# A change to a kernel

A Trainium2 kernel in raw Bass. Each change is traced through the code before it is run; then its result is given, and at the end why.

## The inputs

From the reference program:

~~~python
D_MODEL = 1024
BATCH = 1
SEQ = 512
DEPTH = 1
DEC_BATCH = 8
DEC_SEQ = 1
PAST_LEN = 4096
PAGE_SIZE = 128
PLE_DIM = 256
N_HEADS = 16
QK_NOPE = 64
QK_ROPE = 32
V_HEAD = 64
Q_LORA = 384
KV_LORA = 256
ROPE_THETA = 10000.0
ATTN_SCALE = (QK_NOPE + QK_ROPE) ** -0.5
Q_BLOCK = 128
C_CONV = 512
CONV_WIDTH = 31
CONV_STATE = CONV_WIDTH - 1
N_GROUPS = 4
EXPERTS_PER_GROUP = 8
N_EXPERTS = N_GROUPS * EXPERTS_PER_GROUP
TOP_K = 2
D_EXPERT = 256
MOE_BLOCK = 128
DN_ALPHA = (2 * DEPTH) ** 0.25
DN_BETA = (8 * DEPTH) ** -0.25
LN_EPS = 1e-5
RMS_EPS = 1e-6
NEG_INF = -1e30
OFF_KV = Q_LORA
OFF_KR = OFF_KV + KV_LORA
OFF_CONV = OFF_KR + QK_ROPE
OFF_GA = OFF_CONV + 2 * C_CONV
OFF_GB = OFF_GA + D_MODEL
D_IN = OFF_GB + D_MODEL
IN_OFFSETS = (OFF_KV, OFF_KR, OFF_CONV, OFF_GA, OFF_GB)
kernel_name = "hybrid_conv_mla_hiermoe_deepnorm_step"
~~~

The reference program's inputs, by name, type and shape:

~~~text
x_prompt: float32 [1, 512, 1024]
x_sample: float32 [8, 1, 1024]
cache_ckv: float32 [1, 320, 128, 256]
cache_krope: float32 [1, 320, 128, 32]
state_conv: float32 [1, 8, 30, 512]
page_table: int32 [8, 32]
p_prompt: float32 [1, 1, 512, 256]
p_sample: float32 [1, 8, 1, 256]
w_in: float32 [1, 1024, 3744]
q_norm_g: float32 [1, 384]
w_uq: float32 [1, 384, 1536]
kv_norm_g: float32 [1, 256]
w_uk: float32 [1, 256, 16, 64]
w_uv: float32 [1, 256, 16, 64]
w_o_attn: float32 [1, 1024, 1024]
w_dw: float32 [1, 31, 512]
b_dw: float32 [1, 512]
conv_ln_g: float32 [1, 512]
conv_ln_b: float32 [1, 512]
w_pw2: float32 [1, 512, 1024]
w_out: float32 [1, 1024, 1024]
ln1_g: float32 [1, 1024]
ln1_b: float32 [1, 1024]
w_group: float32 [1, 1024, 4]
w_router: float32 [1, 1024, 32]
w_gate: float32 [1, 32, 1024, 256]
w_up: float32 [1, 32, 1024, 256]
w_down: float32 [1, 32, 256, 1024]
ln2_g: float32 [1, 1024]
ln2_b: float32 [1, 1024]
w_ple_gate: float32 [1, 1024, 1024]
w_ple_proj: float32 [1, 256, 1024]
ple_norm_g: float32 [1, 1024]
~~~

## The kernel

This version passes the check below. Parts that the changes do not touch are left out, as marked.

~~~python
from contextlib import ExitStack
import numpy as np
import concourse.bass as bass
from concourse import mybir
F32 = mybir.dt.float32
I32 = mybir.dt.int32
U32 = mybir.dt.uint32
ALU = mybir.AluOpType
ACT = mybir.ActivationFunctionType
AX = mybir.AxisListType
P = 128
D = 1024
NPR = 512
NS = 8
T = NPR + NS
TH = T // 2
KD = D // P
QL, KVL, ROPE, NOPE, VH = 384, 256, 32, 64, 64
KQ, KKV = QL // P, KVL // P
HEADS = 16
PAIRS = HEADS // 2
CC = 512
KC = CC // P
CW = 31
NA = KKV + 1 + KQ + 2 * KC
B_CKV, B_KR, B_CQ, B_CA, B_CB = 0, KKV, KKV + 1, KKV + 1 + KQ, KKV + 1 + KQ + KC
PAIRW = KQ * P + 2 * KKV * P
# ... lines 28 to 34 stand in the diff
CAP = 64
EPAIRS = NEXP // 2
# ... lines 37 to 93 left out
assert len(K_STEP) == len(T_STEP) == STEPS and len(V_STEP) == STEPS - 1
TAPS_AT, TAPS_END = 2 * AT["a", B_CKV], 2 * AT["cs", 0] - 2
TAPS_LESS = {("ks", 0): 0.2, ("gb", 0): 0.7, ("gb", 1): 0.1, ("kv", 0): 0.0, **{("gb", j): 0.6 for j in range(2, 8)}}
TAPS_PART = [TAPS_LESS.get(UNITS[q // 2], 1.0) for q in range(TAPS_AT, TAPS_END)]
X_AT = [0, 1, 3, 5, KD]
WARM = 3
LAST_AT = [0, 512, 896, D]
N_INI = 8
N_NRM = 4 + 5 + 3
CONV_STEPS = KC * CW
LN_STEPS, FD = 10, 7
R_EARLY = 39
R_EXP, R_EXP2, R_RANK, R_IDX, R_IDS, R_STEPS = 43, 48, 51, 74, 78, 92
# ... lines 107 to 109 left out
SCALE = float((NOPE + ROPE) ** -0.5)
ALPHA = float(2.0 ** 0.25)
PRODUCTS = ["m1", "m6", "m2", "m7", "m5", "m4", "m3"]
# ... lines 113 to 163 left out
VQG, VKG, VBD, VLG, VLB, VDW = 0, 3, 5, 9, 13, 17
# ... lines 165 to 172 left out
A_HT = 12480
# ... lines 174 to 176 left out
A_ACC = A_EXS + KC * NS * CW
# ... lines 178 to 180 left out
A_QS = A_SQ + 5 * T
A_QN = A_QS + 512
# ... lines 183 to 201 stand in the diff
A_KT = A_QT + 8 * NPR
A_V = A_KT + 4 * NPR
# ... lines 204 to 207 left out
assert A_PT + 2 * 2048 <= A_END1
# ... lines 209 to 270 left out
def decoder_layer(nc, a, o):
    ctx = ExitStack()
    with ctx:
        def sb(name, shape, dt=F32):
            return ctx.enter_context(nc.sbuf_tensor(name, shape, dt))
# ... lines 276 to 278 left out
        ps = ctx.enter_context(nc.psum_tensor("ps", [P, 8, 512], F32))
        def at(off, n):
            return arena[:, off:off + n]
# ... lines 282 to 285 left out
        ident, ones, utri, maskw = con[:, CI:CI + P], con[:, C1:C1 + P], con[:, CU:CU + P], con[:, CM:CM + 512]
        xT = at(A_XT, KD * T).rearrange("p (k t) -> p k t", k=KD)
        hT = at(A_HT, NA * T).rearrange("p (b t) -> p b t", b=NA)
# ... lines 289 to 306 left out
        ukt = at(A_UKT, 8 * KVL).rearrange("p (i n) -> p i n", i=8)
        qs = at(A_QS, 512)
# ... lines 309 to 323 stand in the diff
        decay = sb("decay", [P, STEPS])
        rsd = sb("rsd", [P, STEPS])
        lsum = sb("lsum", [P, STEPS])
        fin = sb("fin", [P, 20])
        ckvs = at(A_TMP, KVL)[0:NS]
        krs = sb("krs", [32, NS])
        pw = at(A_PAIR, 2 * PAIRW).rearrange("p (s n) -> p s n", s=2)
        wr = at(A_ROPEW, 2 * ROPEW).rearrange("p (s n) -> p s n", s=2)
        qT = at(A_QT, 8 * NPR).rearrange("p (s x t) -> p s x t", s=4, x=2)
        kT = at(A_KT, 4 * NPR).rearrange("p (s x t) -> p s x t", s=2, x=2)
        vv = at(A_V, 2 * NPR).rearrange("p (s j v) -> p s j v", s=2, j=4)
# ... lines 335 to 338 left out
        mx = sb("mx", [P, 2, 4])
# ... lines 340 to 389 left out
        two, upto, before, place, far, near, shift = (route(32) for _ in range(7))
# ... lines 391 to 439 left out
        s_ini = sem("s_ini")
# ... lines 441 to 457 left out
        s_qd = sem("s_qd")
        s_kv = [sem("s_kva"), sem("s_kvb")]
        s_kvp = [sem("s_kvpa"), sem("s_kvpb")]
        s_ks = sem("s_ks")
        s_st = sem("s_st")
# ... lines 463 to 466 left out
        s_td2 = sem("s_td2")
        s_vs = sem("s_vs")
        s_oa = sem("s_oa")
        s_cs = sem("s_cs")
        s_cse = sem("s_cse")
        s_new = sem("s_new")
        s_fin = sem("s_fin")
# ... lines 474 to 496 left out
        s_olt = sem("s_olt")
# ... lines 498 to 565 left out
                self.yd = sem(n + "yd")
        m = Moe("m_")
# ... lines 568 to 573 stand in the diff
                    ready(k)
                for j in range(4):
                    y = nc.tensor.matmul(ps[32 * j:32 * j + NS, bank, 0:D // 4], rows(k),
# ... lines 577 to 586 left out
        def _(sp):
# ... lines 588 to 599 left out
            numbers = [sp.alloc_register(f"sp_page{j}") for j in range(SPN)]
            def step_pages(n):
                sp.load(numbers, pages[0:1, STEPS * n:STEPS * n + SPN])
                for j in range(SPN):
# ... lines 604 to 609 stand in the diff
            step_pages(1)
            for n in range(2, STEPS):
                if n == 8:
# ... lines 613 to 616 left out
                    sp.dma_start(o["ckv"], hT[:, B_CKV:B_CKV + KKV, :]).then_inc(s_out, 16)
                    sp.dma_start(o["krope"], hT[64:96, B_KR, :]).then_inc(s_out, 16)
# ... lines 619 to 639 left out
            sp.wait_ge(s_fin, 1)
# ... lines 641 to 653 left out
            sp.dma_start(x1[0:NS, 4], a["x"][NPR:T]).then_inc(s_xl, 16)
# ... lines 655 to 785 left out
        def _(pe):
            mm = nc.tensor.matmul
            tr = nc.tensor.transpose
# ... lines 789 to 911 left out
            def query_latent():
                pe.wait_ge(s_qa, 3)
                pe.wait_ge(s_qd, 1)
# ... lines 915 to 921 left out
            def latent_turn():
                pe.wait_ge(s_qa, 4)
                for i in range(4):
                    for c in range(KKV):
                        y = tr(ps[:, 4 + i // 2, KVL * (i % 2) + c * P:KVL * (i % 2) + (c + 1) * P],
                               qlt[:, i * KVL + c * P:i * KVL + (c + 1) * P], ident)
                y.then_inc(s_q4, 1)
# ... lines 929 to 948 stand in the diff
                pe.wait_ge(s_ep, n + 1)
                if n == 0:
# ... lines 951 to 957 stand in the diff
                s = n % 2
                pe.wait_ge(s_td2, n + 1)
                if n == 0:
                    pe.wait_ge(s_qa, 3)
# ... lines 962 to 971 stand in the diff
                mm(ps[:, 7, 0:256], qn.rearrange("p i t -> p (i t)")[:, 0:P], qn.rearrange("p i t -> p (i t)"), start=True, stop=True)
# ... lines 973 to 1026 left out
            def scores(p, s, x):
# ... lines 1028 to 1030 left out
                    pe.wait_ge(s_kout, 2 * p + 2)
                pe.wait_ge(s_rout, 2 * hh + 2)
# ... lines 1033 to 1039 stand in the diff
                    for i in tiles:
                        c0 = P if i == 2 else 0
                        y = mm(ps[:, bank, c0:c0 + (i + 1) * P], qT[:, p % 4, x, i * P:(i + 1) * P],
                               kT[:, s, x, 0:(i + 1) * P], start=True, stop=True)
                    y.then_inc(s_s, 1)
            def turn(p, s, x):
                hh = 2 * p + x
                for bank, tiles in ((5, (0, 2)), (7, (1,)), (6, (3,))):
                    pe.wait_ge(s_pr, 4 * hh + {5: 2, 7: 3, 6: 4}[bank])
# ... lines 1049 to 1058 stand in the diff
                        pe.wait_ge(s_ta, 2 * hh)
                        if x == 0:
                            pe.wait_ge(s_ot, p)
                    for i in tiles:
                        c0 = P if i == 2 else 0
                        for j in range(i + 1):
                            y = tr(ps[:, bank, c0 + j * P:c0 + (j + 1) * P],
# ... lines 1066 to 1075 left out
            def own_turn():
                pe.wait_ge(s_nrm, N_NRM)
                unit_out(NU - 2)
                for c in range(KKV):
                    y = tr(ps[0:NS, 2, c * P:(c + 1) * P], hT[:, B_CKV + c, NPR:T], ident)
                y.then_inc(s_cs, 1)
            def own_scores(r):
# ... lines 1083 to 1094 stand in the diff
                           start=True, stop=True)
                y.then_inc(s_cs, 1)
# ... lines 1097 to 1116 stand in the diff
                pe.wait_ge(s_ot, hi)
                if lo == 0:
# ... lines 1119 to 1131 left out
            gen_k(0, 0)
            own_scores(1)
# ... lines 1134 to 1139 stand in the diff
                scores(p, s, 0)
                if p == 0:
# ... lines 1142 to 1167 left out
            def second_block():
                pe.wait_ge(s_wo[1][0], 16)
                pe.wait_ge(s_mx, 4 * HEADS)
# ... lines 1171 to 1174 left out
            def block_pair(i):
                q0, n = 2 * ((i + 1) % 2), i // 2 + 1 + (i % 2)
                wa, wc = wo[q0], wo[q0 + 1]
                def product(name, left, right):
                    bank, at_n = product_bank(i, name), PRODUCTS.index(name)
                    if i == 0 and bank < 4:
                        pe.wait_ge(s_bt, SUM["b0" if bank < 2 else "b1"])
# ... lines 1182 to 1412 left out
            for u, t in enumerate(ORDER2):
# ... lines 1414 to 1418 left out
                if u == 1:
                    narrow(6, lambda k: fbT[:, 1, k, 0:NS], lambda k: plg[k]).then_inc(s_h, 1)
# ... lines 1421 to 1446 left out
        def _(act):
# ... lines 1448 to 1450 left out
            def soft_step(n):
                g = n % 8
                act.wait_ge(s_st, 2 * n + 2)
                if g > 0:
# ... lines 1455 to 1467 stand in the diff
            block_in(1)
            act.wait_ge(s_x[2], 16)
            for b in range(2, 4):
                block_in(b)
            for i in range(NU):
                kind, j = UNITS[i]
                pair = ps[:, banks_of(i):banks_of(i) + 2, 0:TH]
                if i in PAIRED:
# ... lines 1476 to 1479 left out
                    av(half_out(i, 0, 0), ps[:, paired_bank(p, 0), 0:TH], ACT.Copy).then_inc(s_m1, 1)
                if 2 * i == QSUMS:
                    act.wait_ge(s_ss, 1)
                    av(tmph[:, 2], ps[:, 4:6, 0:TH], ACT.Sqrt, bias=eps[:, 0:1], scale=1.0 / QL).then_inc(s_rt, 1)
                if 2 * i == QHEADS:
                    act.wait_ge(s_q1, 1)
                    av(qs, ps[:, 6, :], ACT.Copy).then_inc(s_qa, 1)
                if 2 * i == QLATENT:
                    act.wait_ge(s_q4, 1)
                    av(qlt, ps[:, 4:6, :].rearrange("p a n -> p (a n)"), ACT.Copy).then_inc(s_qa, 1)
# ... lines 1490 to 1504 left out
                elif kind == "a":
                    if j == B_CQ:
                        act.wait_ge(s_ini, N_INI)
                    av(hTh[:, j], pair, ACT.Sigmoid if j >= B_CB else ACT.Copy).then_inc(s_ua, 1)
                elif kind in ("kr", "kv"):
                    av(hTh[:, B_KR], pair, ACT.Copy).then_inc(s_ua, 1)
                elif kind == "ks":
                    av(tmph[:, 1], pair, ACT.Sqrt, bias=eps[:, 0:1], scale=1.0 / KVL).then_inc(s_ua, 1)
                elif kind == "gb":
                    if j == 0:
                        act.wait_ge(s_gl, 2 * KC)
                    av(sigBh[:, j], pair, ACT.Copy).then_inc(s_ua, 1)
                elif kind == "ga":
# ... lines 1518 to 1520 left out
                    av(mixh[:, j], pair, ACT.Copy).then_inc(s_ua, 1)
                elif kind == "cs" and j == 1:
                    av(tmph[:, 1], pair, ACT.Sqrt, bias=eps[:, 1:2], scale=1.0 / CC).then_inc(s_ua, 1)
# ... lines 1524 to 1526 left out
                if 2 * i + 1 == QTURN:
                    act.wait_ge(s_q2, 1)
                    q4 = ps[0:64, 7, :].rearrange("p (i j t) -> p j i t", i=4, j=4)
                    for half in range(2):
                        av(qn[64 * half:64 * half + 64, :, 0:NS].rearrange("p (j i) t -> p j i t", j=2),
                           q4[:, 2 * half:2 * half + 2, :, 24:32], ACT.Copy).then_inc(s_qa, 1)
                if kind == "kv":
                    act.wait_ge(s_ua, TAKEN_ACT[i])
                    av(tmp[64:128, 0], hT[0:64, B_KR], ACT.Copy).then_inc(s_rt, 1)
# ... lines 1536 to 1556 left out
                if (kind, j) == ("cs", 1):
                    for c in range(KC):
                        act.wait_ge(s_ln, 6 + c)
                        av(aT[:, c], aT[:, c], ACT.Silu, bias=vec[:, VLB + c:VLB + c + 1],
                           scale=vec[:, VLG + c:VLG + c + 1]).then_inc(s_sqc, 1)
            def out_n(p):
                act.wait_ge(s_gn, p + 1)
                for x in range(2):
                    av(qT[0:64, p % 4, x], ps[64 * x:64 * x + 64, 0, :], ACT.Copy).then_inc(s_nout, 1)
            def out_k(p, s):
                act.wait_ge(s_gk, p + 1)
                for x in range(2):
                    av(kT[0:64, s, x], ps[64 * x:64 * x + 64, 1, :], ACT.Copy).then_inc(s_kout, 1)
            def soft(p, x):
                hh = 2 * p + x
                for n, i in enumerate((0, 2, 1, 3)):
                    act.wait_ge(s_mx, 4 * hh + n + 1)
                    nc.scalar.mul(nb[:, x, i:i + 1], mx[:, x, i:i + 1], -SCALE).then_inc(s_nb, 1)
                    act.wait_ge(s_nb, 4 * hh + n + 1)
                    q = prob[:, x, POFF[i]:POFF[i] + (i + 1) * P]
                    av(q, q, ACT.Exp, bias=nb[:, x, i:i + 1], scale=SCALE, accum_out=rs[:, x, i:i + 1]).then_inc(s_ex, 1)
            def out_p(p, x):
# ... lines 1579 to 1581 left out
                for n, (bank, i) in enumerate(((7, 1), (6, 3))):
                    act.wait_ge(s_tp, 3 * hh + n + 2)
                    av(pT[:, x, 0:i + 1, i * P:(i + 1) * P], ps[:, bank, 0:(i + 1) * P].rearrange("p (j q) -> p j q", q=P),
                       ACT.Copy).then_inc(s_ta, 1)
            def out_o(p):
                act.wait_ge(s_o, p + 1)
# ... lines 1588 to 1594 stand in the diff
            for p in range(PAIRS):
                q = 1 - p % 2
# ... lines 1597 to 1601 left out
                if p == 0:
                    act.wait_ge(s_os, 1)
                    av(oT[:, :, NPR:T], ps[:, 5, 0:PAIRS * NS].rearrange("p (k b) -> p k b", k=PAIRS),
                       ACT.Copy).then_inc(s_ose, 1)
# ... lines 1606 to 1615 left out
            for i in range(3):
# ... lines 1617 to 1619 left out
                av(m1s, ps[:, product_bank(i, "m1"), 0:TH], ACT.Copy).then_inc(s_m1, 1)
            def x1_out(u):
# ... lines 1622 to 1625 left out
                for h in range(2):
                    av(x1T[:, 4 * h:4 * h + 4, 0:n], ps[:, 4 + h, :].rearrange("p (k n) -> p k n", k=4)[:, :, 0:n],
                       ACT.Copy).then_inc(s_fe, 1)
            def x1_out_last():
                act.wait_ge(s_fx, TILES)
                act.wait_ge(s_fl, 2 * (TILES - 1) - 1)
                for k in range(4):
                    av(x1T[:, k], ps[:, 4, k * P:(k + 1) * P], ACT.Identity, bias=vec[:, VL1B + k:VL1B + k + 1],
                       scale=vec[:, VL1G + k:VL1G + k + 1]).then_inc(s_fe, 1)
            def logits_out(u):
                n = ROWS[ORDER[u]]
                act.wait_ge(s_fl, 2 * u + 1)
                av(lT[:, 0:n], ps[:, 6 + u % 2, 0:n], ACT.Copy).then_inc(s_fe, 1)
            act.wait_ge(s_f, 1)
            for j in range(4):
                av(parts[0:NS, j * D // 4:(j + 1) * D // 4], ps[32 * j:32 * j + NS, 1, 0:D // 4], ACT.Copy).then_inc(s_fc, 1)
            for u, t in enumerate(ORDER):
                n = ROWS[t]
                act.wait_ge(s_fd, FD * u + 4)
                av(rstd[0:n, 0:1], mv[0:n, 1:2], ACT.Sqrt, bias=eps[0:n, 1:2]).then_inc(s_fa, 1)
# ... lines 1646 to 1704 left out
            def turned(u):
                n = ROWS[ORDER2[u]]
                if u == 0:
                    for k in range(KD):
                        act.wait_ge(s_ht, 1 + k // 4)
                        av(fbT[:, 0, k], ps[:, 4 + k // 4, (k % 4) * P:(k % 4 + 1) * P], ACT.Identity,
                           bias=vec[:, VL2B + k:VL2B + k + 1], scale=vec[:, VL2G + k:VL2G + k + 1]).then_inc(s_hc, 1)
# ... lines 1712 to 1728 left out
            def squares(u):
# ... lines 1730 to 1733 left out
                av(rms[0:n, 1:2], rms[0:n, 0:1], ACT.Sqrt, bias=eps[0:n, 0:1], scale=1.0 / D).then_inc(s_hs, 1)
# ... lines 1735 to 1763 left out
            av(rms[:, 1:2], rms[:, 0:1], ACT.Sqrt, bias=eps[:, 0:1], scale=1.0 / D).then_inc(s_hs, 1)
        @block.vector
        def _(dve):
            v = nc.vector
            v.memset(qn, 0.0).then_inc(s_ini, 1)
            v.memset(eps[:, 0:1], RMS_EPS).then_inc(s_ini, 1)
            v.memset(eps[:, 1:2], LN_EPS).then_inc(s_ini, 1)
            v.memset(eps[:, 2:3], LN_EPS / ALPHA ** 2).then_inc(s_ini, 1)
            v.memset(ext[:, :, 0:CW - 1], 0.0).then_inc(s_ini, 1)
            v.memset(qlat, 0.0).then_inc(s_ini, 1)
            v.memset(qrz, 0.0).then_inc(s_ini, 1)
            v.memset(fin[:], 0.0).then_inc(s_ini, 1)
            dve.wait_ge(s_ini, N_INI)
            def glu():
                dve.wait_ge(s_bt, SUM[f"c12p.{PAIRS_OF - 1}"])
                for c in range(KC):
                    dve.wait_ge(s_ua, TAKEN_ACT[AT["a", B_CB + c]])
                    v.tensor_tensor(ext[:, c, CW - 1:CW - 1 + NPR], hT[:, B_CA + c, 0:NPR], hT[:, B_CB + c, 0:NPR],
                                    ALU.mult).then_inc(s_gl, 1)
                    v.tensor_tensor(exs[:, c, :, CW - 1], hT[:, B_CA + c, NPR:T], hT[:, B_CB + c, NPR:T],
                                    ALU.mult).then_inc(s_gl, 1)
            def conv_s(chunks_of):
                e3 = exw.rearrange("p (b w) -> p b w", b=NS)
                for c in chunks_of:
# ... lines 1788 to 1793 left out
                    v.tensor_reduce(aT[:, c, NPR:T], e3, AX.X, ALU.add).then_inc(s_sc, 1)
# ... lines 1795 to 1797 left out
            def taps(lo, hi):
                for m in range(lo, hi):
# ... lines 1800 to 1806 left out
                        y = v.scalar_tensor_tensor(out=aT[:, c, 0:NPR], in0=win, scalar=wt, in1=aT[:, c, 0:NPR],
                                                   op0=ALU.mult, op1=ALU.add)
# ... lines 1809 to 1815 stand in the diff
                else:
                    v.tensor_scalar(negm[:, n:n + 1], peak[:, n:n + 1], -SCALE, negm[:, n - 1:n], ALU.mult,
                                    ALU.min).then_inc(s_st, 1)
            def turned(n):
                dve.wait_ge(s_ep, n + 1)
                if n % 8 == 0:
                    v.tensor_copy(lsum[:, n:n + 1], rsd[:, n:n + 1]).then_inc(s_ls, 1)
                else:
                    dve.wait_ge(s_dc, n - n // 8)
                    dve.wait_ge(s_ls, n)
                    v.scalar_tensor_tensor(out=lsum[:, n:n + 1], in0=lsum[:, n - 1:n], scalar=decay[:, n:n + 1],
                                           in1=rsd[:, n:n + 1], op0=ALU.mult, op1=ALU.add).then_inc(s_ls, 1)
            def summed(n):
# ... lines 1829 to 1840 stand in the diff
                if q in T_STEP:
# ... lines 1842 to 1921 left out
            for i in range(NU):
# ... lines 1923 to 1931 left out
                if (kind, j) == ("a", B_CQ + 2):
# ... lines 1933 to 1936 left out
                    v.reciprocal(tmp[:, 2], tmp[:, 2]).then_inc(s_nrm, 1)
# ... lines 1938 to 1942 left out
                if 2 * i + 1 == QTURN:
                    dve.wait_ge(s_q2, 1)
                    v.tensor_scalar(qr[64:128].rearrange("p (i j b) -> p i j b", i=4, j=4),
                                    ps[64:128, 7, :].rearrange("p (i j t) -> p i j t", i=4, j=4)[:, :, :, 24:32],
                                    con[64:128, CRQ:CRQ + 1], None, ALU.mult).then_inc(s_qd, 1)
# ... lines 1948 to 1954 stand in the diff
                if 2 * i + 1 == QLTURN:
# ... lines 1956 to 1963 stand in the diff
                        dve.wait_ge(s_sig, 3 + j // 4)
                    dve.wait_ge(s_pu, PU[i])
                    v.tensor_tensor(mixh[:, j], pair, mixh[:, j], ALU.mult).then_inc(s_ud, 1)
                elif (kind, j) == ("cs", 0):
# ... lines 1968 to 1981 left out
                if (kind, j) == ("ks", 0):
                    dve.wait_ge(s_rt, 2)
                    kr, sw = hT[:, B_KR], tmp[:, 0]
                    v.tensor_tensor(sw[64:96], sw[64:96], rsg[64:96], ALU.mult).then_inc(s_nrm, 1)
                    v.tensor_tensor(sw[96:128], sw[96:128], rsin[96:128], ALU.mult).then_inc(s_nrm, 1)
                    v.tensor_tensor(kr[64:96], kr[64:96], rcos[64:96], ALU.mult).then_inc(s_nrm, 1)
                    v.tensor_tensor(kr[96:128], kr[96:128], rsg[96:128], ALU.mult).then_inc(s_nrm, 1)
                    dve.wait_ge(s_nrm, 8)
                    v.tensor_tensor(kr[64:128], kr[64:128], sw[64:128], ALU.add).then_inc(s_nrm, 1)
                if (kind, j) == ("gb", 1):
# ... lines 1992 to 1994 left out
                    v.reciprocal(tmp[:, 1], tmp[:, 1]).then_inc(s_nrm, 1)
# ... lines 1996 to 2013 left out
                if (kind, j) == ("cs", 1):
                    dve.wait_ge(s_ua, TAKEN_ACT[i])
                    v.reciprocal(tmp[:, 2], tmp[:, 1]).then_inc(s_ln, 1)
# ... lines 2017 to 2019 left out
            def out_r(g, heads):
                dve.wait_ge(s_gr, g + 1)
                for hd in heads:
                    rows, p = slice(32 * hd, 32 * hd + 32), 2 * g + hd // 2
                    for r0, table in ((64, rcos), (96, rsin)):
                        v.tensor_tensor(qT[r0:r0 + 32, p % 4, hd % 2], ps[rows, 1, :], table[rows, 0:NPR],
                                        ALU.mult).then_inc(s_rout, 1)
# ... lines 2027 to 2029 left out
            def masks(p, x):
# ... lines 2031 to 2033 left out
                for n, i in enumerate((0, 2, 1, 3)):
                    dve.wait_ge(s_s, 3 * hh + (1, 1, 2, 3)[n])
                    dve.sem_inc(s_own, 1)
                    bank, c0 = (2, 3, 2, 4)[i], P if i == 2 else 0
# ... lines 2038 to 2040 left out
            def scale(p, x):
                hh = 2 * p + x
                for n, i in enumerate((0, 2, 1, 3)):
                    dve.wait_ge(s_ex, 4 * hh + n + 1)
                    v.reciprocal(rr[:, x, i:i + 1], rs[:, x, i:i + 1]).then_inc(s_rc, 1)
# ... lines 2046 to 2048 left out
            def out_p(p, x):
# ... lines 2050 to 2052 left out
                dve.wait_ge(s_tp, 3 * hh + 1)
                for i in (0, 2):
# ... lines 2055 to 2103 stand in the diff
                if p + 1 < PAIRS and p % 2 == 1:
                    out_r(p // 2 + 1, range(4))
# ... lines 2106 to 2481 left out
            def last(u):
# ... lines 2483 to 2488 left out
                v.reciprocal(rms[0:n, 2:3], rms[0:n, 1:2]).then_inc(s_hb, 1)
# ... lines 2490 to 2513 left out
            for h in range(3):
# ... lines 2515 to 2519 left out
                if h == 2:
                    v.tensor_tensor_reduce(sqf[:, part], q, q, 1.0, 0.0, ALU.mult, ALU.add, rms[:, 5:6]).then_inc(s_hs, 1)
                    dve.wait_ge(s_hs, 2 * TILES + 1)
                    v.tensor_reduce(rms[:, 0:1], rms[:, 3:6], AX.X, ALU.add).then_inc(s_hb, 1)
# ... lines 2524 to 2526 left out
            v.reciprocal(rms[:, 2:3], rms[:, 1:2]).then_inc(s_hb, 1)
# ... lines 2528 to 2535 left out
        def _(pool):
            gp = nc.gpsimd
            numbers = [pool.alloc_register(f"pool_page{j}") for j in range(STEPS - SPN)]
            def step_pages(n):
                pool.load(numbers, pages[0:1, STEPS * n + SPN:STEPS * (n + 1)])
                for j in range(STEPS - SPN):
# ... lines 2542 to 2547 stand in the diff
            step_pages(1)
            for n in range(2, STEPS):
                pool.wait_ge(s_vs, n - 1)
                step_pages(n)
            pool.wait_ge(s_vs, STEPS - 1)
            pool.wait_ge(s_nrm, N_NRM)
            for s in range(2):
                for x in range(2):
                    gp.tensor_copy(kT[64:128, s, x], hT[64:128, B_KR, 0:NPR]).then_inc(s_kf, 1)
# ... lines 2557 to 2592 left out
            def extra(p, s, i):
                pool.wait_ge(m.xt, p + 1)
                gp.tensor_copy(idc[:, s:s + 1], idx[:, bass.ds(p + 2, 1)]).then_inc(m.ic, 1)
                gp.tensor_copy(idc[:, 2 + s:3 + s], idy[:, bass.ds(p, 1)]).then_inc(m.ic, 1)
                gp.tensor_copy(idc[:, 4:5], idx[:, bass.ds(p, 1)]).then_inc(m.ic, 1)
# ... lines 2598 to 2655 left out
def laid_out(i):
# ... lines 2657 to 2660 left out
    kr = w_in[:, o_kr:o_kr + ROPE]
# ... lines 2662 to 2682 left out
    state = np.zeros((P, KC, NS, CW), np.float32)
    state[..., :CW - 1] = i["state_conv"][0].transpose(2, 0, 1).reshape(KC, P, NS, CW - 1).transpose(1, 0, 2, 3)
    ex = np.concatenate([i["w_gate"][0], i["w_up"][0]], -1).reshape(NEXP, KD, P, 2 * DE).transpose(0, 2, 1, 3)
    dn = i["w_down"][0].reshape(NEXP, 2, P, D).transpose(0, 2, 1, 3)
    con, rope = constants()
    rows = np.stack([i[n][0] for n in ("ln1_g", "ln1_b", "ln2_g", "ln2_b", "ple_norm_g")])
# ... lines 2689 to 2695 stand in the diff
        "w_out": chunks(i["w_out"][0]),
# ... lines 2697 to 2703 stand in the diff
    }
    return {n: np.ascontiguousarray(v) for n, v in out.items()}
OUTS = {"y": (T, D), "ckv": (P, KKV, T), "krope": (ROPE, T), "conv_p": (P, KC, CW - 1), "conv_s": (P, KC, NS, CW)}
def kernel(**inputs):
# ... lines 2708 to 2716 left out
    y, ckv, kr, cp, cs = (r[f"out_{n}"] for n in ("y", "ckv", "krope", "conv_p", "conv_s"))
    ckv = ckv.transpose(2, 1, 0).reshape(T, KVL)
    kr = kr.T
# ... lines 2720 to 2724 left out
~~~

## The check

Each version is built for the chip and then run in the instruction-level simulator with its race detector on. The run must end, and the outputs must be finite and agree with the reference within bounds. A version can fail by a data race, a semaphore race, a deadlock, NaN or inf, wrong values, a read of memory that it has not written, or a refusal by the build. The simulator fills memory that was never written with NaN and refuses most reads of bytes that still belong to an earlier tile.

## Change 1, to the kernel above

~~~diff
--- before.py
+++ after.py
@@ -28,7 +28,8 @@
 ROPEW = KQ * P
 PAGE, NPAGES = 128, 32
 NPOOL = 5 * NS * NPAGES // 4
-REC = 2 * P + P // 4 + KVL
+REC = 2 * P + KVL
+SIDES, HH = 2, 16
 STEPS = 16
 SPN = 10
 NEXP, NGRP, EPG, DE = 32, 4, 8, 256
@@ -183,19 +184,22 @@
 A_QR = A_QN + 256
 A_W1R = A_OT
 A_QLAT = A_R5
-A_QRZ = A_QLAT + KKV * NS * 32
-A_O = A_QRZ + 4 * NS * 32
+A_QRZ = A_QLAT + SIDES * KKV * NS * 32
+A_O = A_QRZ + 2 * NS * 32
 A_OLAT = A_O + 2 * KVL
 A_OLT = A_OLAT + 2 * KVL
 A_RQ = A_OLT + 512
 A_RC = A_RQ + T
 A_RS = A_RC + T
 A_P = A_RS + T
+A_SWAP = A_P + 512
 A_PTS = A_P + 1024
+A_O2 = A_PTS + 512
 A_KV = A_PTS + 1024
 A_WUQ = A_KV + STEPS * REC
 A_UKT = A_WUQ + KQ * 2048
-A_END1 = A_KV + 2 * STEPS * REC
+A_KR = A_KV + 2 * STEPS * REC
+A_END1 = A_KR + 2 * 4 * P
 assert A_QR + P <= A_OT and A_W1R + 4 * 1024 <= A_XT and A_UKT + 2048 <= A_END1
 A_PAIR = A_XT
 A_QT = A_KV
@@ -309,15 +313,16 @@
         qn = at(A_QN, 256).rearrange("p (i t) -> p i t", i=8)
         qr = at(A_QR, P)
         qlt = at(A_P, 1024)
-        qlat = at(A_QLAT, KKV * NS * 32).rearrange("p (c b h) -> p c b h", c=KKV, b=NS)
-        qrz = at(A_QRZ, 4 * NS * 32).rearrange("p (j b h) -> p j b h", j=4, b=NS)
+        qlat = at(A_QLAT, SIDES * KKV * NS * 32).rearrange("p (c x b h) -> p c x b h", c=KKV, x=SIDES, b=NS)
+        qrz = at(A_QRZ, 2 * NS * 32).rearrange("p (j b h) -> p j b h", j=2, b=NS)
         rec = at(A_KV, 2 * STEPS * REC).rearrange("p (s j n) -> p s j n", s=2, j=STEPS)
         kvr = at(A_KV, 2 * STEPS * REC).rearrange("p (s b u n) -> p s b u n", s=2, b=4, u=4)
-        prb = at(A_P, 1024).rearrange("p (s n) -> p s n", s=2)
-        pts = at(A_PTS, 1024).rearrange("p (s n) -> p s n", s=2)
-        osum = at(A_O, 2 * KVL).rearrange("p (r n) -> p r n", r=2)
-        olat = at(A_OLAT, 2 * KVL).rearrange("p (r n) -> p r n", r=2)
-        olT = at(A_OLT, 512).rearrange("p (r c n) -> p r c n", r=2, c=KKV)
+        krr = at(A_KR, 2 * 4 * P).rearrange("p (s b n) -> p s b n", s=2, b=4)
+        prb = at(A_P, 512).rearrange("p (s n) -> p s n", s=2)
+        pts = at(A_PTS, 512).rearrange("p (s n) -> p s n", s=2)
+        swap = at(A_SWAP, P)
+        osum = [at(off, SIDES * KVL) for off in (A_O, A_O2)]
+        olT = at(A_OLT, 256).rearrange("p (r c n) -> p r c n", r=2, c=KKV)
         wuv = at(A_W1R + 2048, 2048).rearrange("p (c n) -> p c n", c=KKV)
         peak = sb("peak", [P, STEPS])
         negm = sb("negm", [P, STEPS])
@@ -568,6 +573,9 @@
         def weight_slot(p):
             return p % 3, p // 3 + 1
         OV_SLOT, OV_LOADS = 0, sum(k % 3 == 0 for k in range(EPAIRS))
+        def page_keys(n, j):
+            b, u = divmod(j, 4)
+            return krr[64 * (u // 2):64 * (u // 2) + 64, n % 2, b, 64 * (u % 2):64 * (u % 2) + 64]
         def narrow(bank, rows, w, ready=None):
             for k in range(KD):
                 if ready is not None:
@@ -604,6 +612,9 @@
                     pg = sp.snap(numbers[j], min_val=0, max_val=NPOOL - 1)
                     sp.dma_start(rec[:, n % 2, j], a["kv"][bass.ds(pg, 1)].rearrange("a p n -> (a p) n")
                                  ).then_inc(s_kv[n % 2], 16)
+                for j in range(SPN):
+                    pg = sp.snap(numbers[j], min_val=0, max_val=NPOOL - 1)
+                    sp.dma_start(page_keys(n, j), a["kr"][bass.ds(pg, 1)].rearrange("a p n -> (a p) n")).then_inc(s_kv[n % 2], 16)
             sp.wait_ge(s_con, 112)
             step_pages(0)
             sp.wait_ge(s_q4, 1)
@@ -929,20 +940,21 @@
             def k_step(n):
                 s, r = n % 2, n // 8
                 if n == 0:
-                    pe.wait_ge(s_qd, 7)
+                    pe.wait_ge(s_qd, 9)
                 elif n >= 2:
                     pe.wait_ge(s_ep, n - 1)
-                pe.wait_ge(s_kv[s], 16 * SPN * (n // 2 + 1))
-                pe.wait_ge(s_kvp[s], 16 * (STEPS - SPN) * (n // 2 + 1))
+                pe.wait_ge(s_kv[s], 32 * SPN * (n // 2 + 1))
+                pe.wait_ge(s_kvp[s], 32 * (STEPS - SPN) * (n // 2 + 1))
                 bank = 4 + s
                 for c in range(KKV):
+                    for x in range(SIDES):
+                        for bb in range(4):
+                            mm(ps[32 * bb:32 * bb + 32, bank, 0:2 * P], qlat[:, c, x, 4 * r + bb, :],
+                               kvr[:, s, bb, 2 * x:2 * x + 2, c * P:(c + 1) * P], start=(c == 0 and x == 0), stop=False)
+                for j in range(2):
                     for bb in range(4):
-                        mm(ps[32 * bb:32 * bb + 32, bank, :], qlat[:, c, 4 * r + bb, :], kvr[:, s, bb, :, c * P:(c + 1) * P],
-                           start=(c == 0), stop=False)
-                for j in range(4):
-                    for bb in range(4):
-                        y = mm(ps[32 * bb:32 * bb + 32, bank, :].rearrange("p (u j i) -> p j u i", u=4, j=4)[:, j],
-                               qrz[:, j, 4 * r + bb, :], kvr[:, s, bb, :, 2 * P:2 * P + 32], start=False, stop=(j == 3))
+                        y = mm(ps[32 * bb:32 * bb + 32, bank, 0:2 * P].rearrange("p (u j i) -> p j u i", u=2, j=2)[:, j],
+                               qrz[:, j, 4 * r + bb, :], krr[:, s, bb].rearrange("p (u i) -> p u i", u=2), start=False, stop=(j == 1))
                 y.then_inc(s_ks, 1)
             def k_turn(n):
                 s = n % 2
@@ -951,7 +963,7 @@
                     pe.wait_ge(s_qd, 5)
                 else:
                     pe.wait_ge(s_td2, n)
-                for u in range(4):
+                for u in range(2):
                     y = tr(ps[:, 6, u * P:(u + 1) * P], prb[:, s, u * P:(u + 1) * P], ident)
                 y.then_inc(s_tn, 1)
             def v_step(n):
@@ -962,10 +974,11 @@
                     pe.wait_ge(s_qd, 1)
                 else:
                     pe.wait_ge(s_oa, n)
-                for u in range(4):
-                    for bb in range(4):
-                        y = mm(ps[32 * bb:32 * bb + 32, 7, 0:KVL], pts[:, s, u * P + 32 * bb:u * P + 32 * bb + 32],
-                               kvr[:, s, bb, u, 2 * P + 32:REC], start=(u == 0), stop=(u == 3))
+                for x in range(SIDES):
+                    for u in range(2):
+                        for bb in range(4):
+                            y = mm(ps[32 * bb:32 * bb + 32, 7, x * KVL:(x + 1) * KVL], pts[:, s, u * P + 32 * bb:u * P + 32 * bb + 32],
+                                   kvr[:, s, bb, 2 * x + u, 2 * P:REC], start=(u == 0), stop=(u == 1))
                 y.then_inc(s_vs, 1)
             pe.wait_ge(s_ini, 1)
             for _ in range(WARM):
@@ -1033,7 +1046,7 @@
                 if hh == 0:
                     pe.wait_ge(s_kf, 4)
                     pe.wait_ge(s_cse, 1)
-                    pe.wait_ge(s_new, 3)
+                    pe.wait_ge(s_new, 7)
                 else:
                     pe.wait_ge(s_mx, 4 * hh)
                 for bank, tiles in ((2, (0, 2)), (3, (1,)), (4, (3,))):
@@ -1049,10 +1062,8 @@
                     if hh == 0:
                         if bank == 5:
                             pe.wait_ge(s_ose, 1)
-                        elif bank == 7:
-                            pe.wait_ge(s_oa, STEPS)
                         else:
-                            pe.wait_ge(s_olt, 1)
+                            pe.wait_ge(s_olt, 2)
                     elif bank == 5:
                         pe.wait_ge(s_td, 2 * hh)
                     elif bank == 7:
@@ -1083,12 +1094,21 @@
                 if r == 0:
                     pe.wait_ge(s_cse, 2)
                     pe.wait_ge(s_ep, STEPS)
+                    pe.wait_ge(s_qd, 11)
+                    pe.wait_ge(s_st, 2 * STEPS)
+                    mm(ps[:, 4, 2:4], swap, negm[:].rearrange("p (r g) -> p r g", r=2)[:, :, 7], start=True, stop=True)
                 for bb in range(4):
                     b = 4 * r + bb
                     for c in range(KKV):
-                        mm(ps[32 * bb:32 * bb + 32, 4, r:r + 1], qlat[:, c, b, :], hT[:, B_CKV + c, NPR + b:NPR + b + 1],
-                           start=(c == 0), stop=False)
-                    mm(ps[32 * bb:32 * bb + 32, 4, r:r + 1], qrz[0:32, 0, b, :], krs[:, b:b + 1], start=False, stop=True)
+                        for x in range(SIDES):
+                            mm(ps[32 * bb:32 * bb + 32, 4, r:r + 1], qlat[:, c, x, b, :],
+                               hT[:, B_CKV + c, NPR + b:NPR + b + 1], start=(c == 0 and x == 0), stop=False)
+                    mm(ps[32 * bb:32 * bb + 32, 4, r:r + 1], qrz[0:32, 0, b, :], krs[:, b:b + 1], start=False, stop=False)
+                    mm(ps[32 * bb:32 * bb + 32, 4, r:r + 1], qrz[64:96, 0, b, :], hT[64:96, B_KR, NPR + b:NPR + b + 1],
+                       start=False, stop=True)
+            def own_sums():
+                pe.wait_ge(s_new, 5)
+                mm(ps[:, 4, 4:6], swap, fin[:, 10:12], start=True, stop=True).then_inc(s_cs, 1)
             def own_rows():
                 for r in range(2):
                     y = mm(ps[:, 5, r * KVL:(r + 1) * KVL], con[0:NS, CSV + r * P:CSV + (r + 1) * P], ckvs[:, :],
@@ -1097,20 +1117,22 @@
             def out_turn():
                 pe.wait_ge(s_fin, 1)
                 pe.wait_ge(s_td2, STEPS)
-                for r in range(2):
-                    for c in range(KKV):
-                        y = tr(ps[:, 6, (2 * r + c) * P:(2 * r + c + 1) * P], olat[:, r, c * P:(c + 1) * P], ident)
+                for x in range(SIDES):
+                    for r in range(2):
+                        for c in range(KKV):
+                            y = tr(ps[:, 6 + x, (2 * r + c) * P:(2 * r + c + 1) * P],
+                                   osum[r][:, (KKV * x + c) * P:(KKV * x + c + 1) * P], ident)
                 y.then_inc(s_cs, 1)
             def out_heads():
                 pe.wait_ge(s_w1[2], 16 * 9)
                 pe.wait_ge(s_w1[3], 16 * 9)
-                pe.wait_ge(s_olt, 1)
+                pe.wait_ge(s_olt, 2)
                 for hd in range(HEADS):
                     x = hd % 2
                     for c in range(KKV):
                         y = mm(ps[64 * x:64 * x + 64, 5, (hd // 2) * NS:(hd // 2 + 1) * NS],
                                wuv[:, c, hd * VH:(hd + 1) * VH],
-                               olT[:, :, c].rearrange("p r (b h) -> p r b h", h=32)[:, :, :, hd],
+                               olT[:, :, c].rearrange("p r (b h) -> p r b h", h=HH)[:, :, :, hd],
                                start=(c == 0), stop=(c == KKV - 1))
                 y.then_inc(s_os, 1)
             def first_block(lo, hi):
@@ -1134,6 +1156,7 @@
             v_step(STEPS - 1)
             own_rows()
             gen_r(0)
+            own_sums()
             gen_v(0, 0)
             for p in range(PAIRS):
                 s, q = p % 2, 1 - p % 2
@@ -1455,13 +1478,13 @@
                     av(decay[:, n:n + 1], negm[:, n - 1:n], ACT.Exp, bias=negm[:, n:n + 1], scale=-1.0).then_inc(s_dc, 1)
                 if n >= 2:
                     act.wait_ge(s_tn, n - 1)
-                av(prb[:, n % 2], ps[:, 4 + n % 2, :], ACT.Exp, bias=negm[:, n:n + 1], scale=SCALE,
+                av(prb[:, n % 2], ps[:, 4 + n % 2, 0:2 * P], ACT.Exp, bias=negm[:, n:n + 1], scale=SCALE,
                    accum_out=rsd[:, n:n + 1]).then_inc(s_ep, 1)
             def turned(n):
                 act.wait_ge(s_tn, n + 1)
                 if n >= 2:
                     act.wait_ge(s_vs, n - 1)
-                av(pts[:, n % 2], ps[:, 6, :], ACT.Copy).then_inc(s_td2, 1)
+                av(pts[:, n % 2], ps[:, 6, 0:2 * P], ACT.Copy).then_inc(s_td2, 1)
             act.dma_start(w1[:, 0, 0:2], a["w1"][0, :, 0:2]).then_inc(s_w1[0], 16)
             act.dma_start(w1[:, 0, 2:KD], a["w1"][0, :, 2:KD]).then_inc(s_half, 16)
             act.wait_ge(s_x[0], 16)
@@ -1588,7 +1611,7 @@
                 av(oT[:, p, 0:NPR], ps[:, 7, :], ACT.Copy).then_inc(s_ot, 1)
             out_n(0)
             out_k(0, 0)
-            act.wait_ge(s_new, 3)
+            act.wait_ge(s_new, 4)
             av(fin[:, 4:8], fin[:, 0:4], ACT.Exp).then_inc(s_fe2, 1)
             for k in range(2):
                 act.dma_start(ybd[k * T:k * T + P], a["zeros"]).then_inc(s_zf, 16)
@@ -1809,7 +1832,7 @@
                     y.then_inc(s_cv, 1)
             def peaks(n):
                 dve.wait_ge(s_ks, n + 1)
-                v.tensor_reduce(peak[:, n:n + 1], ps[:, 4 + n % 2, :], AX.X, ALU.max).then_inc(s_st, 1)
+                v.tensor_reduce(peak[:, n:n + 1], ps[:, 4 + n % 2, 0:2 * P], AX.X, ALU.max).then_inc(s_st, 1)
                 dve.wait_ge(s_st, 2 * n + 1)
                 if n % 8 == 0:
                     v.tensor_scalar(negm[:, n:n + 1], peak[:, n:n + 1], -SCALE, None, ALU.mult).then_inc(s_st, 1)
@@ -1829,12 +1852,12 @@
                 r = n // 8
                 dve.wait_ge(s_vs, n + 1)
                 if n % 8 == 0:
-                    v.tensor_copy(osum[:, r], ps[:, 7, 0:KVL]).then_inc(s_oa, 1)
+                    v.tensor_copy(osum[r], ps[:, 7, :]).then_inc(s_oa, 1)
                 else:
                     dve.wait_ge(s_dc, n - n // 8)
                     dve.wait_ge(s_oa, n)
-                    v.scalar_tensor_tensor(out=osum[:, r], in0=osum[:, r], scalar=decay[:, n:n + 1],
-                                           in1=ps[:, 7, 0:KVL], op0=ALU.mult, op1=ALU.add).then_inc(s_oa, 1)
+                    v.scalar_tensor_tensor(out=osum[r], in0=osum[r], scalar=decay[:, n:n + 1],
+                                           in1=ps[:, 7, :], op0=ALU.mult, op1=ALU.add).then_inc(s_oa, 1)
             def steps(q):
                 if q in V_STEP:
                     summed(V_STEP[q])
@@ -1948,7 +1971,7 @@
                 if 2 * i == QLATENT:
                     dve.wait_ge(s_q4, 1)
                     for q in range(4):
-                        v.tensor_copy(qrz[32 * q:32 * q + 32, q, :, 0:HEADS].rearrange("p b (j i) -> p b j i", j=4),
+                        v.tensor_copy(qrz[32 * q:32 * q + 32, q % 2, :, HH * (q // 2):HH * (q // 2 + 1)].rearrange("p b (j i) -> p b j i", j=4),
                                       ps[32 * q:32 * q + 32, 6, 0:P].rearrange("p (i j b) -> p b j i", i=4, j=4)
                                       ).then_inc(s_qd, 1)
                 paired_out(2 * i + 1)
@@ -1956,8 +1979,12 @@
                     dve.wait_ge(s_q4, 2)
                     lat = ps[:, 4:6, :].rearrange("p a n -> p (a n)").rearrange("p (i c j t) -> p c t j i", i=4, c=KKV, j=4)
                     for c in range(KKV):
-                        v.tensor_copy(qlat[:, c, :, 0:HEADS].rearrange("p b (j i) -> p b j i", j=4), lat[:, c, 0:NS]
-                                      ).then_inc(s_qd, 1)
+                        for x in range(SIDES):
+                            v.tensor_copy(qlat[:, c, x, :, HH * x:HH * (x + 1)].rearrange("p b (j i) -> p b j i", j=4), lat[:, c, 0:NS]
+                                          ).then_inc(s_qd, 1)
+                    halves = [y.rearrange("p (b x h) -> p b x h", x=SIDES, h=HH) for y in (swap, ident)]
+                    for x in range(SIDES):
+                        v.tensor_copy(halves[0][:, :, x], halves[1][:, :, 1 - x]).then_inc(s_qd, 1)
                 if kind == "pw":
                     steps(2 * i)
                     if j in (0, 4):
@@ -2055,49 +2082,60 @@
                     c0 = P if i == 2 else 0
                     v.tensor_copy(pT[:, x, 0:i + 1, i * P:(i + 1) * P],
                                   ps[:, 5, c0:c0 + (i + 1) * P].rearrange("p (j q) -> p j q", q=P)).then_inc(s_td, 1)
-            def own():
-                last = negm[:].rearrange("p (r g) -> p r g", r=2)[:, :, 7]
-                lpast = lsum[:].rearrange("p (r g) -> p r g", r=2)[:, :, 7]
+            last = negm[:].rearrange("p (r g) -> p r g", r=2)[:, :, 7]
+            lpast = lsum[:].rearrange("p (r g) -> p r g", r=2)[:, :, 7]
+            def own_weights():
                 dve.wait_ge(s_cs, 2)
                 v.scalar_tensor_tensor(out=fin[:, 8:10], in0=ps[:, 4, 0:2], scalar=-SCALE, in1=last, op0=ALU.mult,
                                        op1=ALU.min).then_inc(s_new, 1)
                 dve.wait_ge(s_new, 1)
+                v.tensor_tensor(fin[:, 8:10], ps[:, 4, 2:4], fin[:, 8:10], ALU.min).then_inc(s_new, 1)
+                dve.wait_ge(s_new, 2)
                 v.tensor_tensor(fin[:, 0:2], fin[:, 8:10], last, ALU.subtract).then_inc(s_new, 1)
                 v.scalar_tensor_tensor(out=fin[:, 2:4], in0=ps[:, 4, 0:2], scalar=SCALE, in1=fin[:, 8:10], op0=ALU.mult,
                                        op1=ALU.add).then_inc(s_new, 1)
                 dve.wait_ge(s_fe2, 1)
                 dve.wait_ge(s_ls, STEPS)
                 v.tensor_tensor(fin[:, 10:12], lpast, fin[:, 4:6], ALU.mult).then_inc(s_new, 1)
-                dve.wait_ge(s_new, 4)
-                v.tensor_tensor(fin[:, 10:12], fin[:, 10:12], fin[:, 6:8], ALU.add).then_inc(s_new, 1)
                 dve.wait_ge(s_new, 5)
-                v.reciprocal(fin[:, 12:14], fin[:, 10:12]).then_inc(s_new, 1)
+                v.tensor_tensor(fin[:, 12:14], fin[:, 10:12], fin[:, 6:8], ALU.add).then_inc(s_new, 1)
+            def own():
                 dve.wait_ge(s_new, 6)
+                dve.wait_ge(s_cs, 3)
+                v.tensor_tensor(fin[:, 12:14], ps[:, 4, 4:6], fin[:, 12:14], ALU.add).then_inc(s_new, 1)
+                dve.wait_ge(s_new, 7)
+                v.reciprocal(fin[:, 12:14], fin[:, 12:14]).then_inc(s_new, 1)
+                dve.wait_ge(s_new, 8)
                 v.tensor_tensor(fin[:, 14:16], fin[:, 4:6], fin[:, 12:14], ALU.mult).then_inc(s_new, 1)
                 v.tensor_tensor(fin[:, 16:18], fin[:, 6:8], fin[:, 12:14], ALU.mult).then_inc(s_new, 1)
-                dve.wait_ge(s_new, 8)
+                dve.wait_ge(s_new, 10)
                 dve.wait_ge(s_oa, STEPS)
                 for r in range(2):
-                    v.tensor_scalar(osum[:, r], osum[:, r], fin[:, 14 + r:15 + r], None, ALU.mult).then_inc(s_new, 1)
-                dve.wait_ge(s_new, 10)
-                v.scalar_tensor_tensor(out=olat[:, 0], in0=ps[:, 5, 0:KVL], scalar=fin[:, 16:17], in1=osum[:, 0],
-                                       op0=ALU.mult, op1=ALU.add)
-                v.scalar_tensor_tensor(out=olat[:, 1], in0=ps[:, 5, KVL:2 * KVL], scalar=fin[:, 17:18], in1=osum[:, 1],
-                                       op0=ALU.mult, op1=ALU.add).then_inc(s_fin, 1)
+                    v.tensor_scalar(osum[r], osum[r], fin[:, 14 + r:15 + r], None, ALU.mult).then_inc(s_new, 1)
+                dve.wait_ge(s_new, 12)
+                for r in range(2):
+                    y = v.scalar_tensor_tensor(out=osum[r][:, 0:KVL], in0=ps[:, 5, r * KVL:(r + 1) * KVL], scalar=fin[:, 16 + r:17 + r],
+                                               in1=osum[r][:, 0:KVL], op0=ALU.mult, op1=ALU.add)
+                y.then_inc(s_fin, 1)
             dve.wait_ge(s_cs, 1)
             v.tensor_copy(ckvs[:], ps[0:NS, 2, 0:KVL]).then_inc(s_cse, 1)
             v.tensor_copy(krs[:], hT[64:96, B_KR, NPR:T]).then_inc(s_cse, 1)
             summed(STEPS - 1)
+            own_weights()
+            out_r(0, (0,))
             own()
-            out_r(0, (0, 1))
             out_v(0, 0)
             for p in range(PAIRS):
                 q = 1 - p % 2
                 masks(p, 0)
                 if p == 0:
-                    dve.wait_ge(s_cs, 3)
-                    v.tensor_copy(olT.rearrange("p r c n -> p (r c n)"), ps[:, 6, :]).then_inc(s_olt, 1)
-                    out_r(0, (2, 3))
+                    dve.wait_ge(s_cs, 4)
+                    sides = [ps[:, 6 + x, :].rearrange("p (n x h) -> p n x h", x=SIDES, h=HH)[:, :, x] for x in range(SIDES)]
+                    both = at(A_OLT, 256).rearrange("p (n h) -> p n h", h=HH)
+                    v.tensor_copy(both, sides[0]).then_inc(s_olt, 1)
+                    dve.wait_ge(s_olt, 1)
+                    v.tensor_tensor(both, sides[1], both, ALU.add).then_inc(s_olt, 1)
+                    out_r(0, (1, 2, 3))
                 else:
                     out_p(p - 1, 1)
                 scale(p, 0)
@@ -2542,6 +2580,10 @@
                     pg = pool.snap(numbers[j], min_val=0, max_val=NPOOL - 1)
                     pool.dma_start(rec[:, n % 2, SPN + j], a["kv"][bass.ds(pg, 1)].rearrange("a p n -> (a p) n")
                                    ).then_inc(s_kvp[n % 2], 16)
+                for j in range(STEPS - SPN):
+                    pg = pool.snap(numbers[j], min_val=0, max_val=NPOOL - 1)
+                    pool.dma_start(page_keys(n, SPN + j), a["kr"][bass.ds(pg, 1)].rearrange("a p n -> (a p) n")
+                                   ).then_inc(s_kvp[n % 2], 16)
             pool.wait_ge(s_con, 112)
             step_pages(0)
             pool.wait_ge(s_q4, 1)
@@ -2689,7 +2731,7 @@
     ple = np.concatenate([i["p_prompt"][0].reshape(NPR, -1), i["p_sample"][0].reshape(NS, -1)])
     ckv, ckr = i["cache_ckv"][0], i["cache_krope"][0]
     ckT = ckv.transpose(0, 2, 1).reshape(NPOOL, KKV, P, PAGE).transpose(0, 2, 1, 3).reshape(NPOOL, P, KKV * PAGE)
-    krT = ckr.reshape(NPOOL, 4, 32, ROPE).transpose(0, 1, 3, 2).reshape(NPOOL, P, 32)
+    krT = ckr.reshape(NPOOL, 2, 64, ROPE).transpose(0, 1, 3, 2).reshape(NPOOL, 2 * ROPE, 64)
     steps = i["page_table"].reshape(2, 4, NPAGES // 4, 4).transpose(0, 2, 1, 3)
     out = {
         "xT": chunks(x.T), "x": x, "w1": w1, "wuq": wuq, "ukt": ukt, "wpair": wpair, "wrope": wrope, "wo": blocks(i["w_o_attn"][0]),
@@ -2697,7 +2739,7 @@
         "w_rt": chunks(np.concatenate([i["w_group"][0], i["w_router"][0], np.zeros((D, 28), np.float32)], 1)),
         "wexp": np.concatenate([ex.reshape(NEXP, P, -1), dn.reshape(NEXP, P, -1)], -1),
         "w_plg": chunks(i["w_ple_gate"][0]), "w_plp": chunks(i["w_ple_proj"][0]), "plT": chunks(ple.T),
-        "kv": np.concatenate([ckT, krT, ckv], 2),
+        "kv": np.concatenate([ckT, ckv], 2), "kr": krT,
         "state": state, "vec": vec, "con": con, "rope": rope,
         "lnrows": np.broadcast_to(rows[None], (P, 5, D)), "pages": steps.reshape(1, -1),
         "zeros": np.zeros((P, D), np.float32),
~~~

### Trace

1. Hunks in order.
- Constants: `REC` 544→512; `SIDES, HH = 2, 16`.
- Arena: `qlat` 512→1024 floats, `qrz` 1024→512; new `A_SWAP`, `A_O2`, `A_KR`; `A_END1` is now defined from `A_KR`.
- Views: `krr`, `swap`, `osum` as two 512-wide views; `prb`, `pts`, `olT` halved; `olat` gone.
- `page_keys`; SP gains `kr` DMAs on `s_kv`.
- `k_step`: `s_qd` 9, DMA waits doubled, 256 columns of banks 4/5. `k_turn`: two transposes. `v_step`: two groups filling bank 7.
- `scores`: `s_new` 7. `turn`: `s_oa` wait removed, `s_olt` 2.
- `own_scores`: swap matmul and extra matmuls in bank 4; new `own_sums`, `s_cs` +1.
- `out_turn`: banks 6 and 7 from `osum`. `out_heads`: `s_olt` 2, `h=HH`.
- ACT: narrower reads, `s_new` 4.
- DVE: `peaks`, `summed`, `qrz`/`qlat`/`swap` copies, `own_weights`/`own`, `out_r` split (0,) and (1,2,3).
- Pool: `kr` DMAs on `s_kvp`. Host: `kv` 512 wide, new `kr`.

2. Space. `qlat`+`qrz` stays 1536. The old end lay 32·544 = 17408 past `A_KV`; the new one 32·512+1024 = 17408. `A_WUQ` = `A_KV`+8192, `A_UKT`+2048 = `A_KV`+8192+6144+2048 = `A_KV`+16384, exactly `A_KR`. So `krr` overlaps no query weight, and the assert holds.

3. Aliases. `swap` sits at `A_P`+512..640, inside `qlt` (`A_P`, 1024). Can the copy overwrite `qlt` under a reader? `latent_turn` reads `qlt` and ends with the second `s_q4` increment; the swap copies follow `dve.wait_ge(s_q4, 2)`. ACT's write of `qlt` precedes that through `s_qa` 4. `prb` now ends at +512 and `pts` ends where `A_O2` starts; `osum[1]` ends at `A_KV`. `osum[0]` keeps the bytes of the old `osum`. `osum[1]` is first written by `summed(8)`'s copy. These close.

4. `s_qd`. QTURN gives 1, `qrz` copies 2–5, `qlat` copies 6–9, swap 10–11. The waits 5, 9 and 11 match. Old count 7 = 1+4+2 agrees.

5. DMA counts. SP issues 20 DMAs per step: 320 = 32·`SPN`. Pool issues 12: 192 = 32·6. Step 2 waits 640 and 384, step 15 waits 2560 and 1536. Slot reuse is gated by `s_vs` n−1, which follows `k_step(n-2)` on PE. `page_keys` for j=0..3 fills partitions 0:64 and 64:128 by columns 0:64 and 64:128 of `krr[s, 0]`, each 64×64 like `kr`; all of `krr` is written. The host program's declaration of `a["kr"]` is left out (lines 2708–2716).

6. `k_step` flags. Per quadrant `bb`, only c=0, x=0 has `start`. It writes all 256 columns; the rest accumulate. Values: rows 0:16 carry x=0 heads against pages 0,1, rows 16:32 x=1 against pages 2,3, the other half of `qlat` being memset zero. For rope, q=0,1 write partitions 0:64, j=q%2, columns 0:16; q=2,3 write partitions 64:128, columns 16:32. `krr` partition 64·(u//2)+32·jj+rope, column 64·(u%2)+i holds token 64·jj+i. `qrz[:, j]` is nonzero at jj=j in each half, and the output view `(u j i)` puts it at column 128u+64j+i. Consistent.

7. `v_step` flags. Order: x=0,u=0 start (columns 0:256), x=0,u=1 accumulate, x=1,u=0 start (256:512). The Trainium skill, "PSUM — Partial Sum Buffer", states a start clears the written bits of the bank and quadrant but not the data. The x=0 group is complete by then, so its data survives. Rows of side x are valid only in column half x, which step 11 selects.

8. `own_scores(0)` in bank 4. The swap matmul starts all quadrants and writes columns 2:4; each `bb` group then starts column 0, leaving data at 2:4. `own_scores(1)` writes column 1 likewise. `own_sums` starts columns 4:6; nothing accumulates afterwards. Bank 4's last step use is n=14; `s_ep` 16 and `s_st` 32 cover its readers. `negm[:, :, 7]` is final at `s_st` 32. In the last matmul `qrz[64:96, 0]` (q=2, columns 16:32) and `hT[64:96, B_KR]` both start at partition 64, a legal row tile.

9. That last matmul against its neighbour. `qrz[0:32]` runs on row tile 0 and `qrz[64:96]` on row tile 64, both K=32, back to back, both writing `ps[32*bb:32*bb+32, 4, r:r+1]`. No wait lies between them. The same skill page warns that different row tiles may not access one PSUM bank at the same time and software must synchronise them; measured, two such writes into one bank and quadrant raise the collision error, or give silently wrong sums at 1–2 columns. The old code had one 32-row matmul per group, always on row tile 0, hence never two row tiles of one mode there. The new pair is unordered in this sense: a PSUM bank conflict, first at r=0, bb=0, eight times in all. Whether the detector or the builder models row tiles, the Trainium skill does not say.

10. `s_new` and `s_cs`. `own_weights`: 1, 2, then 3–4 (ACT waits 4), 5 after `s_fe2`, 6. PE `own_sums` waits 5 and raises `s_cs` to 3 (`own_turn` 1, `own_rows` 2). DVE's last bank 4 read is increment 4, so the write is ordered. `own` waits 6 and `s_cs` 3, increments 7 after reading bank 4; `scores` waits 7 before bank 4. Then 8, 9–10, 11–12, `s_fin`. `out_turn` gives `s_cs` 4, which DVE awaits. Liveness: `gen_r(0)` precedes `own_sums` on PE, so `out_r(0, (0,))` proceeds; ACT reaches its `s_new` 4 wait after `out_n(0)`, `out_k(0, 0)`, produced earlier on PE. Increment 2 reads and writes `fin[:, 8:10]` after wait 1. One PSUM tensor input per DVE op throughout.

11. `s_rout` and bank 1. `scores(0, 0)` needs `s_rout` 2, given by head 0. `scores(0, 1)` needs 4, now given after the `olT` ops, which need `out_turn`; since `masks(0,0)` then `s_cs` 3 already preceded `out_r(0,(2,3))`, a cycle arises only if PE issues `scores(0, 1)` before `out_turn`. The printed `if p == 0:` follows `scores(p, s, 0)`; its body is left out. `gen_v`'s bank and waits are also left out.

12. Bank 7 in `out_turn`. `s_fin` follows `own`'s `s_oa` 16 wait, covering `summed(15)`. The removed `s_oa` wait in `turn` is replaced by `s_olt` 2, later still. `both` columns are (r, c, bb, h) = 256, matching `olT`; row x·16+h of bank 6+x is taken. The softmax merge uses the shared maximum through `swap`, sums both sides plus the own term, and adds the own value only in half 0. The final two DVE ops touch different `osum[r]`, one increment on the last as before.

13. Weighing. Counts, layouts, flags and aliases close. The one open finding is step 9: two 32-row matmuls from different row tiles write the same bank, quadrant and column with no wait, issued on every schedule. If it is followed as the skill describes, the race detector reports a PSUM conflict; a build refusal of the pair or a silent pass are the alternatives. The forecast is a data race.

Verdict before the run: it fails with a data race (chance of passing: 36 in 100).

### Result

The version failed with a data race.

~~~text
PsumBankConflict: PSUM bank conflict (core 0): PE WRITE(ps) and the earlier PE WRITE(ps) both use PSUM bank 4, partitions 0-31, and nothing orders them: the earlier instruction is PE instruction #1259 and engine PE is only synchronized with PE instructions through #1250. PSUM collision: two Tensor Engine matmuls from different row tiles (stationary operands at SBUF partitions 0 and 64, tiling mode 32x32) write the same PSUM bank quadrant (partitions 0-31 and 0-31) without ordering. The PE array runs different row tiles of one tiling mode concurrently; on trn2 this is NRT error 1004 (PSUM_COLLISION) at 4 or more fp32 columns per matmul and silently wrong sums at 1-2 columns.
Prior Instruction I-4685 :  PE Matmult out=[dt.float32@ps_set+2048:[[4096, 32], [1, 1]]] in=[dt.float32@krs_set:[[8, 32], [1, 1]], dt.float32@arena_set+27672:[[50768, 32], [1, 32]]] start_tensor_calc=False stop_tensor_calc=False tile_size=(32, 32) tile_position=(0, 0) 
Current Instruction I-4686 :  PE Matmult out=[dt.float32@ps_set+2048:[[4096, 32], [1, 1]]] in=[dt.float32@arena_set+3263184:[[50768, 32], [1, 1]], dt.float32@arena_set+3276824:[[50768, 32], [1, 32]]] start_tensor_calc=False stop_tensor_calc=True tile_size=(32, 32) tile_position=(64, 0) 
~~~

## Trying a fix

Step 9 found it: I-4685 (`krs`, `tile_position=(0, 0)`) and I-4686 (`hT`, `(64, 0)`) write bank 4, partitions 0-31, unordered. The repair must add both halves in one row tile: `qrz[:, 0]` is zero in partitions 32-63 and 96-127, so one 128-row matmul over a replicated `krs` suffices.

~~~diff
--- before.py
+++ after.py
@@ -332,5 +332,5 @@
         fin = sb("fin", [P, 20])
         ckvs = at(A_TMP, KVL)[0:NS]
-        krs = sb("krs", [32, NS])
+        krs = sb("krs", [P, NS])
         pw = at(A_PAIR, 2 * PAIRW).rearrange("p (s n) -> p s n", s=2)
         wr = at(A_ROPEW, 2 * ROPEW).rearrange("p (s n) -> p s n", s=2)
@@ -1104,7 +1104,5 @@
                             mm(ps[32 * bb:32 * bb + 32, 4, r:r + 1], qlat[:, c, x, b, :],
                                hT[:, B_CKV + c, NPR + b:NPR + b + 1], start=(c == 0 and x == 0), stop=False)
-                    mm(ps[32 * bb:32 * bb + 32, 4, r:r + 1], qrz[0:32, 0, b, :], krs[:, b:b + 1], start=False, stop=False)
-                    mm(ps[32 * bb:32 * bb + 32, 4, r:r + 1], qrz[64:96, 0, b, :], hT[64:96, B_KR, NPR + b:NPR + b + 1],
-                       start=False, stop=True)
+                    mm(ps[32 * bb:32 * bb + 32, 4, r:r + 1], qrz[:, 0, b, :], krs[:, b:b + 1], start=False, stop=True)
             def own_sums():
                 pe.wait_ge(s_new, 5)
@@ -2120,5 +2118,7 @@
             dve.wait_ge(s_cs, 1)
             v.tensor_copy(ckvs[:], ps[0:NS, 2, 0:KVL]).then_inc(s_cse, 1)
-            v.tensor_copy(krs[:], hT[64:96, B_KR, NPR:T]).then_inc(s_cse, 1)
+            for q in range(4):
+                y = v.tensor_copy(krs[32 * q:32 * q + 32], hT[64:96, B_KR, NPR:T])
+            y.then_inc(s_cse, 1)
             summed(STEPS - 1)
             own_weights()
~~~

All matmuls of an `own_scores` group now use 128 rows, so no two row tiles meet. The four copies fill every partition of `krs` with finite values, and the zero weights drop the unused quarters. `s_cse` still ends at 2, its increment on the last in-order copy, as `s_fin` does. A wider `krs` takes no more bytes per partition. The remaining risk is a fault that the first stop hid, such as in `out_turn` or a left-out wait. Chance of passing: 80 in 100.

The patched version passed the check.

The patched version passed, which confirms that one 128-row matmul per group adds the rope part of both sides; it was not run on a chip. The patch cures the fault: no second row tile is left in `own_scores`, and no wait is added. The "must" in the text before the diff is too strong: a semaphore wait between the two 32-row matmuls would also order their writes. It gives up the direct read of `hT[64:96, B_KR]` by TensorE and makes four copies into `krs` instead of one. Nothing else of the change is undone.

## Why change 1 failed

The message and the Trainium skill, "PSUM — Partial Sum Buffer", state the same rule: different row tiles of one tiling mode must not write one bank and quadrant unsynchronised. The earlier kernel had the `qrz[0:32]` matmul too, but as the only 32-row matmul of its group, on row tile 0.

On a chip, at one column per matmul, the skill reports silently wrong sums (not run).

The trace in hindsight. Step 9 decided it, and held: it named the pair, the bank and the first quadrant, and 4 quadrants × 2 rows gives its eight pairs. One pointer is false: step 7 says step 11 selects the valid column half of each side, but step 12 covers that selection, from banks 6 and 7 into `both`. The result settles step 9's doubt: the build accepts the pair, and the detector models row tiles.

Step 5 rested on left-out lines for the declaration of `a["kr"]`; the build got past it. Step 11 rested on the left-out body of `if p == 0:` and on `gen_v`. The failing run stopped before those lines. The patched version keeps them and passed, so they hold in the simulator.

To carry over. When a change adds a matmul with fewer than 128 contraction rows, compare the start partition of its operands with those of neighbouring matmuls of the same tile size. Two different row tiles of one tiling mode writing one PSUM bank and quadrant need a wait or an explicit drain between them. Otherwise keep them apart there, for example: give them different banks or quadrants, put both on one row tile, or merge them, as here, into one full-height matmul over operands whose unused rows have zero weights and finite data.
